# A change to a kernel

A Trainium2 kernel in raw Bass. Each change is traced through the code before it is run; then its result is given, and at the end why.

## The inputs

From the reference program:

~~~python
D_MODEL = 2048
BATCH = 1
SEQ = 256
DEPTH = 1
HEAD_DIM = 128
A_HEADS = 8
A_WIDTH = A_HEADS * HEAD_DIM
IDX_HEADS = 16
IDX_DIM = 64
TOPK_MAX = 256
B_HEADS = 4
B_WIDTH = B_HEADS * 2 * HEAD_DIM
Q_BLOCK = 128
ROPE_THETA = 10000.0
NORM_EPS = 1e-6
SUBLN_EPS = 1e-5
SPLIT_SIZES = (
    A_WIDTH, A_WIDTH, A_WIDTH, A_WIDTH,
    IDX_HEADS * IDX_DIM, IDX_DIM, IDX_HEADS,
    B_WIDTH, B_WIDTH, B_WIDTH, B_WIDTH,
    D_MODEL, D_MODEL,
)
IN_COLS = sum(SPLIT_SIZES)
kernel_name = 'hybrid_dsa_diffattn_gated_merge'
_drawn_inputs = setup_inputs
def setup_inputs(seed: int = 0) -> dict:
    key = jax.random.key(seed)
    ks = jax.random.split(key, 16)
    f32 = jnp.float32
    x = jax.random.normal(ks[0], (BATCH, SEQ, D_MODEL), f32)
    positions = jnp.broadcast_to(jnp.arange(SEQ, dtype=jnp.int32), (BATCH, SEQ))
    norm_gain = 1.0 + 0.02 * jax.random.normal(ks[1], (DEPTH, D_MODEL), f32)
    w_in = jax.random.normal(ks[2], (DEPTH, D_MODEL, IN_COLS), f32) * D_MODEL ** -0.5
    a_q_gain = 1.0 + 0.02 * jax.random.normal(ks[3], (DEPTH, HEAD_DIM), f32)
    a_k_gain = 1.0 + 0.02 * jax.random.normal(ks[4], (DEPTH, HEAD_DIM), f32)
    b_q_gain = 1.0 + 0.02 * jax.random.normal(ks[5], (DEPTH, HEAD_DIM), f32)
    b_k_gain = 1.0 + 0.02 * jax.random.normal(ks[6], (DEPTH, HEAD_DIM), f32)
    lambda_q1 = 0.1 * jax.random.normal(ks[7], (DEPTH, HEAD_DIM), f32)
    lambda_k1 = 0.1 * jax.random.normal(ks[8], (DEPTH, HEAD_DIM), f32)
    lambda_q2 = 0.1 * jax.random.normal(ks[9], (DEPTH, HEAD_DIM), f32)
    lambda_k2 = 0.1 * jax.random.normal(ks[10], (DEPTH, HEAD_DIM), f32)
    b_subln_gain = 1.0 + 0.02 * jax.random.normal(ks[11], (DEPTH, 2 * HEAD_DIM), f32)
    w_o_a = jax.random.normal(ks[12], (DEPTH, A_WIDTH, D_MODEL), f32) * A_WIDTH ** -0.5
    w_o_b = jax.random.normal(ks[13], (DEPTH, B_WIDTH, D_MODEL), f32) * B_WIDTH ** -0.5
    w_out = jax.random.normal(ks[14], (DEPTH, D_MODEL, D_MODEL), f32) * D_MODEL ** -0.5
    return {'x': x, 'positions': positions, 'norm_gain': norm_gain, 'w_in': w_in,
            'a_q_gain': a_q_gain, 'a_k_gain': a_k_gain, 'b_q_gain': b_q_gain, 'b_k_gain': b_k_gain,
            'lambda_q1': lambda_q1, 'lambda_k1': lambda_k1, 'lambda_q2': lambda_q2, 'lambda_k2': lambda_k2,
            'b_subln_gain': b_subln_gain, 'w_o_a': w_o_a, 'w_o_b': w_o_b, 'w_out': w_out}
def setup_inputs(seed=0):
    import zlib
    import numpy as np
    out = dict(_drawn_inputs(seed))
    spreads = {}
    factors = {'norm_gain': 4.18,
     'a_q_gain': 8.0,
     'a_k_gain': 8.0,
     'b_q_gain': 8.0,
     'b_k_gain': 8.0,
     'lambda_k1': 57.728,
     'lambda_q2': 7.039,
     'lambda_k2': 4.773,
     'b_subln_gain': 27.199,
     'lambda_q1': 8.0}
    for name, (base, spread) in spreads.items():
        noise = np.random.default_rng([zlib.crc32(name.encode()), seed]).standard_normal(out[name].shape)
        drawn = base * np.exp(spread * noise) if base else spread * noise
        out[name] = __import__('jax').numpy.asarray(drawn.astype(out[name].dtype))
    for name, factor in factors.items():
        out[name] = (out[name] * factor).astype(out[name].dtype)
    return out
~~~

## The kernel

This version passes the check below. Parts that the changes do not touch are left out, as marked.

~~~python
from contextlib import ExitStack
import concourse.bass as bass
from concourse import mybir
from concourse.alu_op_type import AluOpType as ALU
ACT = mybir.ActivationFunctionType
F32 = mybir.dt.float32
F32R = mybir.dt.float32r
I32 = mybir.dt.int32
P = 128
D = 2048
S = 256
LAST_PIECES = ((0, slice(0, 512)), (1, slice(0, 256)), (1, slice(256, 512)))
RT = S // P
KT = D // P
HD = 128
IDX_HEADS, IDX_DIM = 16, 64
TOPK = S // 4
A_HEADS, B_HEADS = 8, 4
NORM_EPS, SUBLN_EPS = 1e-6, 1e-5
LAMBDA_INIT = 0.2
SCALE = HD ** -0.5
IDX_SCALE = IDX_HEADS ** -0.5 * IDX_DIM ** -0.5
CW = 512
BLOCK = 32
# ... lines 25 to 31 stand in the diff
KIWI = IDX_DIM + IDX_HEADS
IDX_W = (384, 384, 256 + KIWI)
IDX_BLOCKS = tuple(w // P for w in IDX_W)
A_W = A_HEADS * HD
# ... lines 36 to 42 left out
C_QK, C_V, C_G, C_M = 3, 11, 15, 19
C_O = 27
U_O = C_O * CK
U_W = U_O + 8 * 4
# ... lines 47 to 49 left out
U_A = U_TOPK + CK
U_B = U_A + 4 * A_HEADS
# ... lines 52 to 54 left out
NEG = -1.0e30
MARK = -3.0e38
TWO_PI_1 = 6.28125
TWO_PI_2 = 0.0019350051879882812
TWO_PI_3 = 3.0199159819e-07
# ... lines 60 to 73 stand in the diff
    at = (c - C_INDEX) % 2 * CK + i
    h = at - 1 if at <= 4 else at // 2 + 1 if at % 2 == 0 else None
# ... lines 76 to 78 left out
def index_homes(c, h):
    h = h % 8
# ... lines 81 to 87 stand in the diff
    out_rows = out[0].rearrange("(r p) d -> p r d", p=P)
    with ExitStack() as ctx:
        place = [-(-nc.sbuf_base // 64) * 64]
        def sb(name, shape, dt=F32, at=None):
            size = 4
            for n in shape[1:]:
                size *= n
            offset = place[0] if at is None else at
            if at is None:
                place[0] += -(-size // 64) * 64
                assert place[0] <= nc.sbuf_usable_end, (name, place[0])
            return nc.alloc_sbuf_tensor_at(name, shape, dt, offset=offset)
        def sem(name):
            return ctx.enter_context(nc.semaphore(name))
        raw = sb("raw", [P, RING, 2, CW])
# ... lines 103 to 109 stand in the diff
        x_own = sb("x_own", [P, RT, D], at=qk_at + 4 * 24 * S)
        ogT_hi = sb("ogT_hi", [P, KT, S], F32R, at=qk_at)
        ogT_lo = sb("ogT_lo", [P, KT, S], F32R, at=qk_at + 4 * KT * S)
        QI, QA, KA, QB, KB = 0, 8, 16, 24, 32
        v_at = place[0]
        v = sb("v", [P, RT, 2 * A_W])
        v_r = sb("v_r", [P, RT, 2 * A_W], F32R, at=v_at)
        g_at = place[0]
        g = sb("g", [P, RT, 2 * A_W])
        g_r = sb("g_r", [P, RT, 2 * A_W], F32R, at=g_at)
# ... lines 120 to 123 left out
        gainT, freq = xt[:, 0:KT], xt[:, KT:X_FRONT]
# ... lines 125 to 128 left out
        def of_four(n, part, home):
            maps = home[:, :, :].rearrange("p r (j s) -> p j r s", s=CW)
            first = {0: 0, 1: 0, 2: 4, 3: 4}[(n - C_QK) // 2] + 2 * ((n - C_QK) % 2)
# ... lines 132 to 134 left out
            return home[:, at:at + 4, cols].rearrange("p (a b) s -> p a b s", b=2)
        def x_tile(k):
# ... lines 137 to 143 stand in the diff
        stage_r = sb("stage_r", [P, RT, CW], F32R, at=stage_at)
        roped_at = place[0]
        roped = sb("roped", [P, RT, CW])
        roped_r = sb("roped_r", [P, RT, CW], F32R, at=roped_at)
        swapped_at = place[0]
        swapped = sb("swapped", [P, RT, CW])
# ... lines 150 to 152 left out
        def blocks_of(t):
            return t[:, :, :].rearrange("p r (b c i) -> p c (r b) i", c=P // BLOCK, i=BLOCK)
        landing = v[:, 0, A_W:2 * A_W]
        KEPT = 8 * 16
# ... lines 157 to 163 stand in the diff
        def by_three(t):
            return t.rearrange("p b (q i) -> p b q i", i=BLOCK)
# ... lines 166 to 170 left out
        gated_home = nc.dram_tensor("gated", (4, P, RT * CW), F32, kind="Internal").ap()
# ... lines 172 to 186 left out
        probs = [work_flat[1][:, i * QB_COLS:(i + 1) * QB_COLS] for i in range(2)]
        probs_r = [roped_r[:, :, :].rearrange("p r n -> p (r n)")[:, i * QB_COLS:(i + 1) * QB_COLS] for i in range(2)]
# ... lines 189 to 202 stand in the diff
        pos_i = sb("pos_i", [P, RT], I32)
        pos_f = sb("pos_f", [P, RT])
        half = sb("half", [P, 8])
        small = sb("small", [P, 96])
        ss_x, ms_x, rstd = small[:, 0:2], small[:, 2:4], small[:, 4:6]
        ss_h, ms_h, r_h = small[:, 8:16], small[:, 16:24], small[:, 24:32]
# ... lines 209 to 214 stand in the diff
        lams = v0[:, 512:1024].rearrange("p (i d) -> p i d", i=4)
        lam_prod = v0[:, 1024:1280].rearrange("p (i d) -> p i d", i=2)
        v1 = v[:, 1, :]
        def phases(n):
            return v1[:, 64 + 128 * n:192 + 128 * n]
        ang, turns, red1, red2, red3, red4, absr, sin_t, cos_t, nsin_t = (phases(n) for n in range(10))
# ... lines 221 to 228 stand in the diff
        tab_si = g[:, 1, 128:256].rearrange("p (r d) -> p r d", r=RT)
        ps = ctx.enter_context(nc.psum_tensor("ps", [P, 8, CW], F32))
        T0, S0 = 4, 6
        x_landed = [sem(f"x_landed_{i}") for i in range(len(X_CUTS) - 1)]
        phases_landed = sem("phases_landed")
        consts_landed = sem("consts_landed")
        x_own_landed = [sem(f"x_own_landed_{r}") for r in range(RT)]
        raw_landed = [sem(f"raw_landed_{i}") for i in range(RING)]
        res_landed = sem("res_landed")
        out_landed = sem("out_landed")
        ident_ready, ident_made = sem("ident_ready"), sem("ident_made")
        causal_ready = sem("causal_ready")
        pool_wrote = sem("pool_wrote")
        hi_ready, lo_ready, unit_done = sem("hi_ready"), sem("lo_ready"), sem("unit_done")
        raw_first = [sem(f"raw_first_{i}") for i in range(EARLY)]
        hi_first, lo_first = sem("hi_first"), sem("lo_first")
        x_hi_first, x_lo_first = sem("x_hi_first"), sem("x_lo_first")
        chunk_out, tail_out = sem("chunk_out"), sem("tail_out")
        split_T, split_hi, split_lo = sem("split_T"), sem("split_hi"), sem("split_lo")
        reduced, sin_ready = sem("reduced"), sem("sin_ready")
        index_tables_ready, tables_ready = sem("index_tables_ready"), sem("tables_ready")
        lam_sums, lam_exps = sem("lam_sums"), sem("lam_exps")
        x_squares, rstd_ready = sem("x_squares"), sem("rstd_ready")
        h_squares, r_h_ready, rope_done = sem("h_squares"), sem("r_h_ready"), sem("rope_done")
        qk_turned, turned_kept, turned_back = sem("qk_turned"), sem("turned_kept"), sem("turned_back")
        qkT_ready, qk_lo_ready = sem("qkT_ready"), sem("qk_lo_ready")
        index_turns, indexT_ready, index_lo_ready = sem("index_turns"), sem("indexT_ready"), sem("index_lo_ready")
        index_kept, index_back = ([sem(f"index_{what}_{n}") for n in range(C_QK)] for what in ("kept", "back"))
        idx_scores, idx_relu, idx_added = sem("idx_scores"), sem("idx_relu"), sem("idx_added")
        scores, neg_max_ready, probs_ready = sem("scores"), sem("neg_max_ready"), sem("probs_ready")
# ... lines 259 to 351 left out
        def _(pool):
# ... lines 353 to 366 left out
            def mark(ins):
                ins.then_inc(pool_wrote, 1)
                wrote[0] = wrote[0] + 1
            def settle():
                pool.wait_ge(pool_wrote, wrote[0])
            tt, ts = nc.gpsimd.tensor_tensor, nc.gpsimd.tensor_scalar
            def root(out, mean, total, n, width, eps):
                mark(ts(mean, total, 1.0 / n, eps, ALU.mult, ALU.add))
                settle()
                return tt(out, mean, half[:, 0:width], ALU.pow)
# ... lines 377 to 397 left out
            tt(absr, turns, red1, ALU.subtract).then_inc(reduced, 1)
            pool.wait_ge(sin_ready, 2)
            mark(ts(nsin_t, sin_t, -1.0, None, ALU.mult))
            settle()
            rows = [[t[:, r * 64:(r + 1) * 64] for t in (cos_t, nsin_t, sin_t)] for r in range(RT)]
            for r, (c_r, *s_r) in enumerate(rows):
                for b in range(2):
# ... lines 405 to 412 stand in the diff
                for b in range(2):
                    half_b, other = slice(b * 64, b * 64 + 64), slice(64 - b * 64, 128 - b * 64)
                    tt(tab_c[:, :, r, half_b], gains[:, :, half_b],
                       c_r.unsqueeze(1).to_broadcast(half_shape), ALU.mult).then_inc(tables_ready, 1)
# ... lines 417 to 429 stand in the diff
                        to = index_landing[t][c * BLOCK:(c + 1) * BLOCK, :]
                        pool.dma_start(to.rearrange("j (q n) -> j q n", q=P // BLOCK), index_rows[c]
                                       ).then_inc(index_back[t], 16)
                pool.wait_ge(qk_turned, n + 1)
                pool.dma_start(turned_home, swapped[:, :, :].rearrange("p r n -> p (r n)")).then_inc(turned_kept, 16)
# ... lines 435 to 466 left out
            for n in range(3):
# ... lines 468 to 471 left out
                if n > 0:
                    pool.wait_ge(split_lo, 2 * n + 16)
                for c in range(P // BLOCK):
                    to = roped[c * BLOCK:(c + 1) * BLOCK, :, :].rearrange("j r n -> j (r n)")
                    pool.dma_start(to.rearrange("j (q n) -> j q n", q=P // BLOCK), turned_rows[c]).then_inc(turned_back, 16)
        @block.tensor
        def _(pe):
            mm = nc.tensor.matmul
            def unit(u, slot, k0, s_hi, s_lo, bank, first, last, width=CW):
                w_hi, w_lo = (t[:, slot, :, 0:width] for t in (hi, lo))
                pe.wait_ge(lo_ready, u + 1)
# ... lines 483 to 489 stand in the diff
                    ins = mm(o, a_lo, w_hi[:, j], start=False, stop=j == 1 and last)
# ... lines 491 to 516 stand in the diff
                        o = ps[:, bank, b * S + r * P:b * S + (r + 1) * P]
                        ins = nc.tensor.transpose(o.bitcast(F32R), rows(b, r), ident_r[:, :])
                ins.then_inc(split_T, 1)
            def warm_up(count):
                for _ in range(count):
# ... lines 522 to 532 stand in the diff
            with pe.Fori(0, 3) as pair:
                for turn in range(2):
# ... lines 535 to 628 left out
            def projections(n):
                for branch in range(2):
                    for i in range(4):
                        first = isinstance(n, int)
                        if i == 0 and first:
                            pe.wait_ge(chunk_out, C_O - 1 + branch)
# ... lines 635 to 647 stand in the diff
                    ins = mm(o, a_lo, hi[:, slot, j, :], start=False, stop=stop and j == 1)
                return ins
            def last_units():
# ... lines 651 to 656 left out
                for n, (r, cols) in enumerate(LAST_PIECES):
                    if n == 0:
                        continue
# ... lines 660 to 666 stand in the diff
                    ins.then_inc(last_pieces, 1)
# ... lines 668 to 670 left out
            for n in range(4):
                for i in range(CK):
# ... lines 673 to 675 left out
                        pe.wait_ge(tail_out, 6 + n + 1)
# ... lines 677 to 683 stand in the diff
            activation = nc.scalar.activation
            at = slice(0, X_FRONT + X_CUTS[1] * S)
            act.dma_start(xt[:, at], x_columns[:, at]).then_inc(x_landed[0], 16)
            def split_hi_step(t, dst, k0, bank):
                act.wait_ge(split_T, t - 21)
                activation(dst[:, bass.ds(k0, 2), :], ps[:, bank, :].rearrange("p (k s) -> p k s", k=2),
                           ACT.Copy).then_inc(split_hi, 1)
            def x_hi(t):
                for j in range(len(X_CUTS) - 1):
# ... lines 693 to 700 stand in the diff
                           ACT.Copy).then_inc((hi_first, hi_ready)[j], 1)
            def gated_hi(a, r):
                if a == 0 and r == 0:
                    act.wait_ge(heads_psum, A_HEADS + B_HEADS)
                if a >= 2 and r == 0:
                    act.wait_ge(split_lo, 8 + 2 * (a - 1))
                act.wait_ge(gated_back[a], 64)
                activation(k_tiles(ogT_hi, a, r), gated_columns(a, r), ACT.Copy).then_inc(split_hi, 1)
            def make_hi(u, slot, turn, width=CW):
                act.wait_ge(raw_landed[slot], turn * 16 + 16)
                if not isinstance(u, int) or u >= RING:
                    act.wait_ge(unit_done, u - (RING - 1))
                activation(hi[:, slot, :, 0:width], raw[:, slot, :, 0:width], ACT.Copy).then_inc(hi_ready, 1)
            def make_hi_ahead(c, i):
                width = chunk_width(c + (i + RING) // CK) if isinstance(c, int) else CW
                make_hi(c * CK + (i + RING), i % RING, c * 2 + (i // RING + 1), width)
# ... lines 717 to 729 stand in the diff
                    act.wait_ge(rope_done, n)
                width = IDX_BLOCKS[n] * P
                chunk_to(n, lambda r: stage[:, r, 0:width], width=width)
            def qk_chunk(n, bank):
                act.wait_ge(rope_done, n)
                chunk_to(n, lambda r: stage[:, r, :], bank=bank)
                act.wait_ge(chunk_out, n + 1)
                if n > C_QK:
                    act.wait_ge(turned_kept, 16 * (n - C_QK))
                for r in range(RT):
                    for h in range(4):
                        at = slice(h * HD, (h + 1) * HD)
                        j = 4 * r + h
                        ins = activation(swapped[:, r, at], stage[:, r, at], ACT.Square,
                                         accum_out=ss_h[:, j:j + 1])
                ins.then_inc(h_squares, 1)
# ... lines 746 to 755 left out
            def index_T_out(n):
                act.wait_ge(index_back[n], 64)
                first, blocks = QI + sum(IDX_BLOCKS[:n]), IDX_BLOCKS[n]
                activation(by_three(qk_hi[:, first:first + blocks, P:S]), index_columns(n, 1)[:, 0:blocks], ACT.Copy)
                ins = activation(by_three(qkT[:, first:first + blocks, 0:P]), index_columns(n, 0)[:, 0:blocks], ACT.Copy)
                if n == C_QK - 1:
                    for r in range(RT):
                        activation(ki_hi[:, r * P:(r + 1) * P].rearrange("p (q i) -> p q i", i=BLOCK),
                                   index_columns(n, r)[:, blocks], ACT.Copy)
                    ins = activation(ki_first.rearrange("p (q i) -> p q i", i=BLOCK), index_columns(n, 0)[:, blocks], ACT.Copy)
                ins.then_inc(indexT_ready, 1)
# ... lines 767 to 772 stand in the diff
                if FIRST_UNITS[u][0] == 0:
                    x_hi(FIRST_UNITS[u][1])
                if u < EARLY:
                    early_hi(u, 0)
# ... lines 777 to 806 stand in the diff
                    if i == 0:
# ... lines 808 to 814 stand in the diff
                act.wait_ge(neg_max_ready, tile + 1)
                for t, at in enumerate((slice(0, P), slice(P, QB_COLS))):
                    j = 2 * n + t
                    ins = activation(probs[buf][:, at], masked[buf][:, at], ACT.Exp, scale=SCALE,
                                     bias=neg_max[:, j:j + 1], accum_out=sum_p[:, j:j + 1])
                ins.then_inc(probs_ready, 1)
            def probsT_out(head, buf):
                act.wait_ge(probsT_psum, head + 1)
                activation(probsT[buf] if head < A_HEADS else pT_hi[buf], ps[:, T0 + buf, 0:QB_COLS], ACT.Copy).then_inc(probsT_ready, 1)
# ... lines 824 to 906 left out
        def _(dve):
            tt, stt, ts = nc.vector.tensor_tensor, nc.vector.scalar_tensor_tensor, nc.vector.tensor_scalar
            wrote = [0]
            def mark(ins):
                ins.then_inc(dve_wrote, 1)
                wrote[0] = wrote[0] + 1
            def settle():
                dve.wait_ge(dve_wrote, wrote[0])
            def split_lo_step(t, dst, src_hi, k0, bank):
                dve.wait_ge(split_hi, t + 1)
# ... lines 917 to 924 stand in the diff
                x_lo_tile(2 * t + 1).then_inc(split_lo, 1)
            def make_lo(u, slot, width=CW):
                dve.wait_ge(hi_ready, u + 1)
                tt(lo[:, slot, :, 0:width], raw[:, slot, :, 0:width], hi[:, slot, :, 0:width].bitcast(F32),
                   ALU.subtract).then_inc(lo_ready, 1)
            def make_lo_ahead(c, i):
                width = chunk_width(c + (i + RING) // CK) if isinstance(c, int) else CW
                make_lo(c * CK + (i + RING), i % RING, width)
            def rope_products(n, width, cos_of, sin_of, rows, cols=CW):
                heads, hw = cols // width, width // 2
                src, cos_out, sin_out = (t[:, :, 0:cols].rearrange("p r (h d) -> p r h d", d=width)
                                         for t in (stage, roped, swapped))
                if 0 in rows and 0 < n <= C_QK:
                    dve.wait_ge(index_turns, n)
                if 0 in rows and n > C_QK:
                    dve.wait_ge(turned_kept, 16 * (n - C_QK))
                for r in rows:
                    c_tab = cos_of(r).unsqueeze(1).to_broadcast([P, heads, width])
                    mark(tt(cos_out[:, r], src[:, r], c_tab, ALU.mult))
                    for b in range(2):
                        half_b, other = slice(b * hw, (b + 1) * hw), slice((1 - b) * hw, (2 - b) * hw)
# ... lines 946 to 963 left out
            def index_rope(n, step):
# ... lines 965 to 1002 stand in the diff
                first, blocks = sum(IDX_BLOCKS[:n]), IDX_BLOCKS[n]
                ins = tt(by_three(qi_lo[:, first:first + blocks, :]), index_columns(n, 1)[:, 0:blocks],
                         by_three(qk_hi[:, QI + first:QI + first + blocks, P:S]).bitcast(F32), ALU.subtract)
                if n == C_QK - 1:
                    for r in range(RT):
                        to, rounded = (t[:, r * P:(r + 1) * P].rearrange("p (q i) -> p q i", i=BLOCK) for t in (ki_lo, ki_hi))
# ... lines 1009 to 1021 left out
            dve.wait_ge(x_hi_first, 1)
            x_lo_tile(0).then_inc(x_lo_first, 1)
            dve.wait_ge(split_hi, 1)
            x_lo_tile(1).then_inc(split_lo, 1)
            for j in range(2):
                dve.wait_ge((hi_first, hi_ready)[j], 1)
                tt(lo[:, 0, j, 0:IDX_W[0]], raw[:, 0, j, 0:IDX_W[0]], hi[:, 0, j, 0:IDX_W[0]].bitcast(F32),
                   ALU.subtract).then_inc((lo_first, lo_ready)[j], 1)
            for u in range(1, FIRST_END):
# ... lines 1031 to 1055 stand in the diff
                    if 1 <= i <= 3:
                        norm_rope(c - 1, (c - 1 - C_QK) // 2, i - 1)
                    if i == 3:
# ... lines 1059 to 1065 stand in the diff
                dve.wait_ge(scores, tile + 1)
                for t, at in enumerate((slice(0, P), slice(P, QB_COLS))):
# ... lines 1068 to 1072 left out
                ts(neg_max[:, 2 * n:2 * n + 2], max_s[:, 2 * n:2 * n + 2], -SCALE, None,
                   ALU.mult).then_inc(neg_max_ready, 1)
# ... lines 1075 to 1200 left out
            def gate_b_and_merge(n):
                dve.wait_ge(unit_done, n * 8 + (U_O + 8))
                a_part, b_part = (m[:, :, bass.ds(n * CW + b * D, CW)] for b in range(2))
                tt(b_part, ps[:, 2:4, :], b_part, ALU.mult).then_inc(tail_out, 1)
                dve.wait_ge(tail_out, n * 2 + 2)
                tt(stage[:, :, :], a_part, b_part, ALU.add).then_inc(merged, 1)
            def turn_merged(n):
                dve.wait_ge(merged, n + 1)
                dve.wait_ge(turned_kept, 16 * n + KEPT)
                nc.vector.transpose(swapped[:, :, :].rearrange("p r n -> p (r n)"), blocks_of(stage)).then_inc(merged_turned, 1)
# ... lines 1211 to 1219 stand in the diff
                for i in range(8):
                    u = U_O + 8 * n + i
                    if 1 <= n <= 4 and i == 0:
                        gate_b_and_merge(n - 1)
                        if n < 4:
                            turn_merged(n - 1)
# ... lines 1226 to 1232 stand in the diff
                            dve.wait_ge(chunk_out, C_O)
                        gate_a(n)
# ... lines 1235 to 1271 left out
~~~

## The check

Each version is built for the chip and then run in the instruction-level simulator with its race detector on. The run must end, and the outputs must be finite and agree with the reference within bounds. A version can fail by a data race, a semaphore race, a deadlock, NaN or inf, wrong values, a read of memory that it has not written, or a refusal by the build. The simulator fills memory that was never written with NaN and refuses most reads of bytes that still belong to an earlier tile. The race detector takes semaphore waits and drains, with what follows from them, as order. Queue order serves between TensorE's matmuls and transposes, except in the row-tile case below; on another engine it does not order a compute instruction's write after an earlier compute instruction's read, whatever the distance. It also counts as data races, when nothing orders them, two engines on one PSUM bank and 32-partition quadrant, reads included; two matmuls from different row tiles of one tiling mode into one bank and quadrant; and two Pool instructions in which different Q7 cores both read or both write the same 16 partitions, the cores being counted from each operand's start partition. A wait on an engine's compute instruction covers its earlier compute instructions. Most reads of SBUF or PSUM bytes last written under another tensor's name are refused, padding included.

## Change 1, to the kernel above

~~~diff
--- before.py
+++ after.py
@@ -25,7 +25,8 @@
 X_CUTS = (0, 1, 2, 4, 6, 8, 10, 12, 14, 16)
 X_FRONT = KT + HD // 2
 EARLY = 3
-X_OWN_AFTER = ((1, 3), (1, 5), (1, 7), (2, 1))
+X_OWN_AFTER = ((2, 1), (2, 3), (2, 5), (2, 7))
+LO_STEP, LO_W = P + P // 2, P + P // 2 + P
 CK = 8
 RING = 4
 WARM_UP = 9
@@ -60,14 +61,17 @@
 ROUND = 12582912.0
 PI_BELOW = 3.1415925
 HALF_PI = 1.5707963267948966
-FIRST_UNITS = ((0, 0), (1, 0), (0, 1), (1, 1)) + tuple((c, i) for c in range(2) for i in range(2, CK))
-FIRST_END = CK + 2
+PACKED = 2
+FIRST_UNITS = tuple((c, i) for i in range(CK) for c in range(PACKED))
+FIRST_END = 2 * CK - 1
 assert IDX_W[0] == IDX_W[1]
 def chunk_end(c):
     return FIRST_END if isinstance(c, int) and c == 0 else c * CK + CK
 def chunk_width(c):
     return IDX_W[c] if c < C_QK else CW
 INDEX_CHUNKS = (C_INDEX, C_INDEX + 2)
+INDEX_OUT = ((1, 7), (2, 3), (3, 0))
+INDEX_ROPE = (2 * CK, 2 * CK + 4, 3 * CK + 1)
 def index_head(c, i):
     if not C_INDEX <= c < C_INDEX + 4:
         return None
@@ -81,7 +85,7 @@
     wide = (chunk_bank(c + 1), chunk_bank(c + 1) + 1, 4, 5)[h // 4 * 2 + h % 2]
     return (6 + h % 2, h // 2 * P), (wide, h // 2 % 2 * S)
 def chunk_bank(c):
-    return 2 * ((c + 1) % 2)
+    return 6 if c == PACKED else 2 * ((c + 1) % 2)
 def build_layer(nc, x, x_columns, positions, w_in, a_q_gain, a_k_gain, b_q_gain, b_k_gain,
                 lambda_q1, lambda_k1, lambda_q2, lambda_k2, b_subln_gain, w_o_a, w_o_b, w_out, out):
     x_rows = x[0].rearrange("(r p) d -> p r d", p=P)
@@ -103,7 +107,12 @@
         hi = sb("hi", [P, RING, 2, CW], F32R)
         lo = sb("lo", [P, RING, 2, CW], F32R)
         hT_hi = sb("hT_hi", [P, KT, S], F32R)
-        hT_lo = sb("hT_lo", [P, KT, S], F32R)
+        hT_lo_flat = sb("hT_lo", [P, KT * LO_W + P // 2], F32R)
+        hT_lo = hT_lo_flat[:, 0:KT * LO_W].rearrange("p (k n) -> p k n", n=LO_W)
+        def lo_rows(k, r):
+            return hT_lo[:, k, r * LO_STEP:r * LO_STEP + P]
+        def packed_rows(k):
+            return hT_lo[:, k, P // 2:P // 2 + P]
         qk_at = place[0]
         qkT = sb("qkT", [P, 5 * 8, S])
         qk_hi = sb("qk_hi", [P, 5 * 8, S], F32R, at=qk_at)
@@ -137,7 +146,6 @@
             return xt[:, X_FRONT + k * S:X_FRONT + (k + 1) * S]
         vb_hi = qk_hi[:, 0:8, :].rearrange("p (r b) s -> p r (b s)", r=RT)
         vb_lo = v_r[:, :, A_W:2 * A_W]
-        ident = sb("ident", [P, P])
         ident_r = sb("ident_r", [P, P], F32R)
         stage_at = place[0]
         stage = sb("stage", [P, RT, CW])
@@ -157,7 +165,7 @@
         index_home = nc.dram_tensor("index", (C_QK, P, RT * 3 * P), F32, kind="Internal").ap()
         def three_blocks(first):
             return qkT[:, first:first + 3, :].rearrange("p b s -> p (b s)")
-        index_turned = [three_blocks(at) for at in (16, 19, 24)]
+        index_turned = [three_blocks(at) for at in (16, 19, 8)]
         index_landing = [three_blocks(at) for at in (32, 35, 27)]
         def index_columns(n, r):
             return index_landing[n].rearrange("p (q r b i) -> p r b q i", q=P // BLOCK, r=RT, i=BLOCK)[:, r]
@@ -189,14 +197,16 @@
         probsT = [work_flat[2][:, i * QB_COLS:(i + 1) * QB_COLS] for i in range(2)]
         pT_hi = [swapped_r[:, :, :].rearrange("p r n -> p (r n)")[:, i * QB_COLS:(i + 1) * QB_COLS] for i in range(2)]
         rel = masked + probs
+        score_at = place[0]
         score = sb("score", [P, QB_COLS])
+        ident = sb("ident", [P, P], at=score_at)
         bias_a_at = place[0]
         bias_a = sb("bias_a", [P, QB_COLS])
         pT_lo = sb("pT_lo", [P, QB_COLS], F32R, at=bias_a_at)
         bias_b = sb("bias_b", [P, QB_COLS])
-        ki_hi = sb("ki_hi", [P, S], F32R)
         ki_lo, ki_first = g_r[:, 1, S:2 * S], g[:, 1, 2 * S:2 * S + P]
         qi_lo = g_r[:, 1, 2 * S + P:2 * S + 9 * P].rearrange("p (b s) -> p b s", s=P)
+        ki_hi = g_r[:, 1, 2 * S + 9 * P:2 * S + 11 * P]
         w_idx = sb("w_idx", [P, RT, IDX_HEADS])
         sub_gain = sb("sub_gain", [P, 2 * HD])
         top8 = sb("top8", [P, 2, 8])
@@ -209,6 +219,7 @@
         lam_s, lam_e, neg_lam = small[:, 32:34], small[:, 34:36], small[:, 36:37]
         max_s, neg_max, sum_p = small[:, 40:44], small[:, 44:48], small[:, 48:52]
         inv_p, mix = small[:, 52:56], small[:, 56:58]
+        rstd_2 = small[:, 58:60]
         ss_o, ms_o, r_o, f_o = small[:, 60:62], small[:, 62:64], small[:, 64:66], small[:, 66:68]
         v0 = v[:, 0, :]
         gains = v0[:, 0:512].rearrange("p (i d) -> p i d", i=4)
@@ -221,8 +232,7 @@
         kst = v1[:, 1408:1568].rearrange("p (r n) -> p r n", r=RT)
         k_cos = v1[:, 1568:1696].rearrange("p (r n) -> p r n", r=RT)
         k_swap = v1[:, 1696:1824].rearrange("p (r n) -> p r n", r=RT)
-        kr = v0[:, 1280:1536].rearrange("p (r n) -> p r n", r=RT)
-        kr_r = v_r[:, 0, 1280:1536].rearrange("p (r n) -> p r n", r=RT)
+        kr = v1[:, 64:320].rearrange("p (r n) -> p r n", r=RT)
         tab_c = g[:, 0, 0:1024].rearrange("p (i r d) -> p i r d", i=4, r=RT)
         tab_s = g[:, 0, 1024:2048].rearrange("p (i r d) -> p i r d", i=4, r=RT)
         tab_ci = g[:, 1, 0:128].rearrange("p (r d) -> p r d", r=RT)
@@ -405,8 +415,6 @@
                     half_b = slice(b * 32, b * 32 + 32)
                     nc.gpsimd.tensor_copy(tab_ci[:, r, half_b], c_r[:, 0:64:2]).then_inc(index_tables_ready, 1)
                     nc.gpsimd.tensor_copy(tab_si[:, r, half_b], s_r[b][:, 0:64:2]).then_inc(index_tables_ready, 1)
-            pool.wait_ge(x_squares, 1)
-            root(rstd, ms_x, ss_x, D, RT, NORM_EPS).then_inc(rstd_ready, 1)
             half_shape = [P, 4, HD // 2]
             pool.wait_ge(consts_landed, 9 * 16)
             for r, (c_r, *s_r) in enumerate(rows):
@@ -417,13 +425,19 @@
                     tt(tab_s[:, :, r, half_b], gains[:, :, other],
                        s_r[b].unsqueeze(1).to_broadcast(half_shape), ALU.mult).then_inc(tables_ready, 1)
             ts(sub_gain[:, :], sub_gain[:, :], 1.0 - LAMBDA_INIT, None, ALU.mult).then_inc(tables_ready, 1)
-            for n in range(C_QK):
-                pool.wait_ge(index_turns, n + 1)
-                pool.dma_start(index_home[n], index_turned[n]).then_inc(index_kept[n], 16)
+            pool.wait_ge(x_squares, RT)
+            root(rstd, ms_x, ss_x, D, RT, NORM_EPS).then_inc(rstd_ready, 1)
+            def keep_index(t):
+                pool.wait_ge(index_turns, t + 1)
+                pool.dma_start(index_home[t], index_turned[t]).then_inc(index_kept[t], 16)
+            keep_index(0)
+            keep_index(1)
             for n in range(8):
                 pool.wait_ge(h_squares, n + 1)
                 root(r_h, ms_h, ss_h, HD, 8, NORM_EPS).then_inc(r_h_ready, 1)
-                for t in range(C_QK if n == 0 else 0):
+                if n == 1:
+                    keep_index(2)
+                for t in range(C_QK if n == 1 else 0):
                     pool.wait_ge(index_kept[t], 16)
                     index_rows = index_home[t].rearrange("(q j) (c n) -> c j q n", j=BLOCK, c=P // BLOCK)
                     for c in range(P // BLOCK):
@@ -483,7 +497,7 @@
                 order = [(j, r) for j in range(2) for r in range(RT)]
                 for j, r in order:
                     a_hi = s_hi[:, k0 + j, r * P:(r + 1) * P]
-                    a_lo = s_lo[:, k0 + j, r * P:(r + 1) * P]
+                    a_lo = s_lo(k0 + j, r)
                     o = ps[:, bank + r, 0:width]
                     mm(o, a_hi, w_hi[:, j], start=first and j == 0, stop=False)
                     mm(o, a_hi, w_lo[:, j], start=False, stop=False)
@@ -491,26 +505,29 @@
                 ins.then_inc(unit_done, 1)
             def early_unit(u):
                 c, unit_k = FIRST_UNITS[u]
-                def products(stationary, moving, j, first=False, last=False):
-                    for r in range(RT):
-                        ins = mm(ps[:, chunk_bank(c) + r, 0:IDX_W[0]], stationary[:, 2 * unit_k + j, r * P:(r + 1) * P],
-                                 moving[:, u % RING, j, 0:IDX_W[0]], start=first, stop=last)
-                    return ins
+                bank = chunk_bank(c)
+                o_0, o_1 = ps[:, bank, 0:IDX_W[0]], ps[:, bank + 1, 0:IDX_W[0]]
                 for j in range(2):
+                    k, w_hi = 2 * unit_k + j, hi[:, u % RING, j, 0:IDX_W[0]]
+                    first = unit_k == 0 and j == 0
                     pe.wait_ge(hi_first if j == 0 and u < EARLY else hi_ready, u + 1)
-                    pe.wait_ge(x_hi_first if j == 0 and u == 0 else split_hi, unit_k + 1)
-                    products(hT_hi, hi, j, first=unit_k == 0 and j == 0)
+                    pe.wait_ge(x_hi_first if j == 0 and u == 0 else split_hi, 2 if j == 0 and u == 0 else unit_k + 1)
+                    mm(o_1, hT_hi[:, k, P:S], w_hi, start=first, stop=False)
                     pe.wait_ge(x_lo_first if j == 0 and u == 0 else split_lo, unit_k + 1)
-                    products(hT_lo, hi, j)
+                    mm(o_1, lo_rows(k, 1), w_hi, start=False, stop=False)
+                    mm(o_0, packed_rows(k), w_hi, start=first, stop=False)
                 for j in range(2):
+                    k, w_lo = 2 * unit_k + j, lo[:, u % RING, j, 0:IDX_W[0]]
+                    last = unit_k == CK - 1 and j == 1
                     pe.wait_ge(lo_first if j == 0 and u == 0 else lo_ready, u + 1)
-                    ins = products(hT_hi, lo, j, last=unit_k == CK - 1 and j == 1)
+                    mm(o_1, hT_hi[:, k, P:S], w_lo, start=False, stop=last)
+                    ins = mm(o_0, packed_rows(k), w_lo, start=False, stop=last)
                 ins.then_inc(unit_done, 1)
             def w_in_unit(c, i, bank, width=CW):
                 if not isinstance(c, int) or c >= 2:
-                    if i == 0:
+                    if i == 0 and not (isinstance(c, int) and c == PACKED):
                         pe.wait_ge(chunk_out, c - 1)
-                    unit(c * CK + i, i % RING, 2 * i, hT_hi, hT_lo, bank, i == 0, i == CK - 1, width)
+                    unit(c * CK + i, i % RING, 2 * i, hT_hi, lo_rows, bank, i == 0, i == CK - 1, width)
             def transpose_step(rows, bank):
                 for b in range(2):
                     for r in range(RT):
@@ -522,11 +539,8 @@
                     mm(ps[:, S0 + 1, 0:P], zeros, zeros, start=True, stop=True)
             zeros = nc.const_aps.tensor(0.0, [P, P], F32)
             warm_up(WARM_UP)
-            for u, (c, i) in enumerate(FIRST_UNITS):
-                if u < FIRST_END:
-                    early_unit(u)
-                else:
-                    unit(u, u % RING, 2 * i, hT_hi, hT_lo, chunk_bank(1), False, i == CK - 1, IDX_W[1])
+            for u in range(len(FIRST_UNITS)):
+                early_unit(u)
             for c in range(2, C_QK + 2):
                 for i in range(CK):
                     w_in_unit(c, i, chunk_bank(c), chunk_width(c))
@@ -635,13 +649,14 @@
                             pe.wait_ge(split_lo, 8 + 4 * (branch + 1))
                         if i == 0 and not first:
                             pe.wait_ge(tail_out, n * 2 + (branch - 1))
-                        unit(n * 8 + (U_O + 4 * branch + i), i, 8 * branch + 2 * i, ogT_hi, ogT_lo, 2 * branch,
+                        unit(n * 8 + (U_O + 4 * branch + i), i, 8 * branch + 2 * i, ogT_hi,
+                             lambda k, r: ogT_lo[:, k, r * P:(r + 1) * P], 2 * branch,
                              i == 0, i == 3)
             def row_products(i, r, stop):
                 u, slot = U_END - CK + i, i % RING
                 pe.wait_ge(lo_ready, u + 1)
                 for j in range(2):
-                    a_hi, a_lo = (t[:, 2 * i + j, r * P:(r + 1) * P] for t in (hT_hi, hT_lo))
+                    a_hi, a_lo = hT_hi[:, 2 * i + j, r * P:(r + 1) * P], lo_rows(2 * i + j, r)
                     o = ps[:, 2 + r, :]
                     mm(o, a_hi, hi[:, slot, j, :], start=False, stop=False)
                     mm(o, a_hi, lo[:, slot, j, :], start=False, stop=False)
@@ -660,7 +675,7 @@
                     o = ps[:, S0 + n - 1, cols]
                     for j in range(2):
                         k = KT - 2 + j
-                        a_hi, a_lo = (t[:, k, r * P:(r + 1) * P] for t in (hT_hi, hT_lo))
+                        a_hi, a_lo = hT_hi[:, k, r * P:(r + 1) * P], lo_rows(k, r)
                         mm(o, a_hi, hi[:, slot, j, cols], start=j == 0, stop=False)
                         mm(o, a_hi, lo[:, slot, j, cols], start=False, stop=False)
                         ins = mm(o, a_lo, hi[:, slot, j, cols], start=False, stop=j == 1)
@@ -677,7 +692,7 @@
                     if n == 0 and i in (0, 4, 6, 7):
                         pe.wait_ge(split_lo, {0: 20, 4: 22, 6: 23, 7: 24}[i])
                     if n < 3 or i < CK - RING:
-                        unit(U_W + CK * n + i, i % RING, 2 * i, hT_hi, hT_lo, 2 * (n % 2), i == 0, i == CK - 1)
+                        unit(U_W + CK * n + i, i % RING, 2 * i, hT_hi, lo_rows, 2 * (n % 2), i == 0, i == CK - 1)
             last_units()
         @block.scalar
         def _(act):
@@ -693,8 +708,11 @@
                     if X_CUTS[j] == 2 * t:
                         act.wait_ge(x_landed[j], 16)
                 for k in (2 * t, 2 * t + 1):
+                    x_hi_again(k)
                     ins = activation(hT_hi[:, k, :], x_tile(k), ACT.Copy, scale=gainT[:, k:k + 1])
                 ins.then_inc(split_hi, 1)
+            def x_hi_again(k):
+                return activation(hT_lo[:, k, P:LO_STEP], x_tile(k)[:, P // 2:P], ACT.Copy, scale=gainT[:, k:k + 1])
             def early_hi(u, j):
                 act.wait_ge((raw_first[u], raw_landed[u])[j], 16)
                 activation(hi[:, u, j, 0:IDX_W[0]], raw[:, u, j, 0:IDX_W[0]],
@@ -717,13 +735,14 @@
             def chunk_to(c, dst, func=ACT.Copy, bank=None, width=CW):
                 bank = chunk_bank(c) if bank is None else bank
                 act.wait_ge(unit_done, chunk_end(c))
+                if isinstance(c, int) and c < PACKED:
+                    activation(swapped[P // 2:P, 0, 0:width], ps[0:P // 2, bank, 0:width], func)
                 for r in range(RT):
                     own = isinstance(c, int) and c < C_QK
                     ins = activation(dst(r), ps[:, bank + r, 0:width], func, scale=1.0 if own else rstd[:, r:r + 1])
                 if isinstance(c, int) and c == C_QK - 1:
                     for r in range(RT):
-                        ins = activation(kst[:, r, :], ps[:, bank + r, width:width + KIWI], func,
-                                         scale=rstd[:, r:r + 1])
+                        ins = activation(kst[:, r, :], ps[:, bank + r, width:width + KIWI], func)
                 ins.then_inc(chunk_out, 1)
             def index_chunk(n):
                 if n > 0:
@@ -767,6 +786,8 @@
             early_hi(0, 0)
             act.wait_ge(x_landed[0], 16)
             act.wait_ge(x_landed[1], 16)
+            x_hi_again(0).then_inc(x_hi_first, 1)
+            x_hi_again(1)
             activation(hT_hi[:, 1, :], x_tile(1), ACT.Copy, scale=gainT[:, 1:2]).then_inc(split_hi, 1)
             early_hi(0, 1)
             for u in range(1, FIRST_END):
@@ -777,30 +798,24 @@
                     early_hi(u, 1)
                 else:
                     make_hi(u, u % RING, u // RING, IDX_W[0])
-            for i in range(FIRST_END - RING, CK):
-                if i == CK - 1:
-                    act.wait_ge(reduced, 1)
-                    activation(sin_t, ang, ACT.Sin).then_inc(sin_ready, 1)
-                    activation(cos_t, absr, ACT.Sin, scale=-1.0, bias=HALF_PI).then_inc(sin_ready, 1)
-                make_hi_ahead(0, i)
             for c in range(1, C_QK + 2):
-                for i in range(CK):
-                    if c == 2 and i in (2, 4):
-                        r = (i - 2) // 2
+                for i in range(FIRST_END - RING - CK if c == 1 else 0, CK):
+                    if (c, i) == (1, 4):
+                        act.wait_ge(reduced, 1)
+                        activation(sin_t, ang, ACT.Sin).then_inc(sin_ready, 1)
+                        activation(cos_t, absr, ACT.Sin, scale=-1.0, bias=HALF_PI).then_inc(sin_ready, 1)
+                    if c == C_QK and i in (1, 4):
+                        r = i // 4
                         act.wait_ge(x_own_landed[r], 2 * 16)
-                        junk = qkT[:, 8 * r:8 * (r + 1), :].rearrange("p a b -> p (a b)")
-                        ins = activation(junk, x_own[:, r, :], ACT.Square, accum_out=ss_x[:, r:r + 1])
-                        if r == RT - 1:
-                            ins.then_inc(x_squares, 1)
-                    if c == 1 and i == 2:
-                        index_chunk(0)
-                    if (c, i) == (3, 0):
+                        act.wait_ge(x_squares, r)
+                        junk = qkT[:, 0:8, :].rearrange("p a b -> p (a b)")
+                        activation(junk, x_own[:, r, :], ACT.Square, accum_out=ss_x[:, r:r + 1]).then_inc(x_squares, 1)
+                    if (c, i) in INDEX_OUT:
+                        index_chunk(INDEX_OUT.index((c, i)))
+                    if (c, i) == (C_QK + 1, 0):
                         act.wait_ge(rstd_ready, 1)
-                    if c >= 2 and i == 0:
-                        if c <= C_QK:
-                            index_chunk(c - 1)
-                        else:
-                            qk_chunk(c - 1, chunk_bank(c - 1))
+                    if c > C_QK and i == 0:
+                        qk_chunk(c - 1, chunk_bank(c - 1))
                     make_hi_ahead(c, i)
             for c in range(C_QK + 2, C_V):
                 for i in range(CK):
@@ -808,7 +823,7 @@
                         qk_chunk(c - 1, chunk_bank(c - 1))
                     if i == 2:
                         qkT_out(c - 2)
-                    if c == C_QK + 2 and 3 <= i <= 5:
+                    if c == C_QK + 3 and 3 <= i <= 5:
                         index_T_out(i - 3)
                     make_hi_ahead(c, i)
             def exps(tile, buf, n):
@@ -917,8 +932,9 @@
                 tt(dst[:, bass.ds(k0, 2), :], ps[:, bank, :].rearrange("p (k s) -> p k s", k=2),
                    src_hi[:, bass.ds(k0, 2), :].bitcast(F32), ALU.subtract).then_inc(split_lo, 1)
             def x_lo_tile(k):
-                return stt(hT_lo[:, k, :], x_tile(k), gainT[:, k:k + 1], hT_hi[:, k, :].bitcast(F32),
-                           ALU.mult, ALU.subtract)
+                to = hT_lo_flat[:, k * LO_W:k * LO_W + 2 * LO_STEP].rearrange("p (r n) -> p r n", r=RT)[:, :, 0:P]
+                x_k, rounded = (t.rearrange("p (r n) -> p r n", r=RT) for t in (x_tile(k), hT_hi[:, k, :].bitcast(F32)))
+                return stt(to, x_k, gainT[:, k:k + 1], rounded, ALU.mult, ALU.subtract)
             def x_lo(t):
                 dve.wait_ge(split_hi, t + 1)
                 x_lo_tile(2 * t)
@@ -965,38 +981,45 @@
                 if step == 0:
                     dve.wait_ge(index_tables_ready, 4 * RT)
                     dve.wait_ge(chunk_out, n + 1)
+                    if n < PACKED:
+                        upper = stage[P // 2:P, 0, 0:IDX_BLOCKS[n] * P]
+                        mark(tt(upper, upper, swapped[P // 2:P, 0, 0:IDX_BLOCKS[n] * P], ALU.add))
+                        settle()
                     rope_products(n, IDX_DIM, lambda r: tab_ci[:, r, :], lambda r: tab_si[:, r, :], range(RT),
                                   IDX_BLOCKS[n] * P)
-                if n == C_QK - 1 and step == 0:
-                    mark(tt(k_cos, kst[:, :, 0:IDX_DIM], tab_ci, ALU.mult))
-                    for b in range(2):
-                        half_b, other = slice(b * 32, b * 32 + 32), slice(32 - b * 32, 64 - b * 32)
-                        mark(tt(k_swap[:, :, half_b], kst[:, :, other], tab_si[:, :, half_b], ALU.mult))
-                    dve.wait_ge(rstd_ready, 1)
-                    for r in range(RT):
-                        mark(ts(w_idx[:, r, :], kst[:, r, IDX_DIM:KIWI], rstd[:, r:r + 1], IDX_SCALE,
-                                ALU.mult, ALU.mult))
-                if n == C_QK - 1 and step == 1:
-                    settle()
-                    for b in range(2):
-                        mark(tt(kr[:, :, b * IDX_DIM:(b + 1) * IDX_DIM], k_cos, k_swap, ALU.add))
-                if step == 1:
+                else:
                     rope_sum(IDX_BLOCKS[n] * P)
+            def turned_by_row_tile(n):
+                return index_turned[n].rearrange("p (c r b i) -> p r c b i", c=P // BLOCK, r=RT, i=BLOCK)
             def index_turn(n):
                 dve.wait_ge(rope_done, n + 1)
                 if n == 0:
                     dve.wait_ge(split_lo, 8)
-                if n == C_QK - 1:
-                    dve.wait_ge(x_squares, 1)
-                    settle()
-                to = index_turned[n].rearrange("p (c r b i) -> p r c b i", c=P // BLOCK, r=RT, i=BLOCK)
                 for r in range(RT):
                     src = roped[:, r, 0:IDX_BLOCKS[n] * P].rearrange("p (b c i) -> p c b i", c=P // BLOCK, i=BLOCK)
-                    ins = nc.vector.transpose(to[:, r, :, 0:IDX_BLOCKS[n]], src)
-                if n == C_QK - 1:
-                    for r in range(RT):
-                        src = kr[:, r, :].rearrange("p (c i) -> p c i", i=BLOCK)
-                        ins = nc.vector.transpose(to[:, r, :, IDX_BLOCKS[n]], src)
+                    ins = nc.vector.transpose(turned_by_row_tile(n)[:, r, :, 0:IDX_BLOCKS[n]], src)
+                if n < C_QK - 1:
+                    ins.then_inc(index_turns, 1)
+                else:
+                    mark(ins)
+            def index_key():
+                dve.wait_ge(rstd_ready, 1)
+                mark(stt(rstd_2, rstd, IDX_SCALE, rstd, ALU.mult, ALU.mult))
+                for r in range(RT):
+                    own = rstd[:, r:r + 1]
+                    mark(stt(k_cos[:, r], kst[:, r, 0:IDX_DIM], own, tab_ci[:, r], ALU.mult, ALU.mult))
+                    for b in range(2):
+                        half_b, other = slice(b * 32, b * 32 + 32), slice(32 - b * 32, 64 - b * 32)
+                        mark(stt(k_swap[:, r, half_b], kst[:, r, other], own, tab_si[:, r, half_b], ALU.mult, ALU.mult))
+                settle()
+                for r in range(RT):
+                    mark(ts(w_idx[:, r, :], kst[:, r, IDX_DIM:KIWI], rstd_2[:, r:r + 1], None, ALU.mult))
+                for b in range(2):
+                    mark(tt(kr[:, :, b * IDX_DIM:(b + 1) * IDX_DIM], k_cos, k_swap, ALU.add))
+                settle()
+                for r in range(RT):
+                    src = kr[:, r, :].rearrange("p (c i) -> p c i", i=BLOCK)
+                    ins = nc.vector.transpose(turned_by_row_tile(C_QK - 1)[:, r, :, IDX_BLOCKS[-1]], src)
                 ins.then_inc(index_turns, 1)
             def index_lo_out(n):
                 dve.wait_ge(indexT_ready, n + 1)
@@ -1031,25 +1054,25 @@
                 if FIRST_UNITS[u][0] == 0:
                     x_lo(FIRST_UNITS[u][1])
                 make_lo(u, u % RING, IDX_W[0])
-            for i in range(FIRST_END - RING, CK):
-                make_lo_ahead(0, i)
             for c in range(1, C_QK + 2):
-                for i in range(CK):
+                for i in range(FIRST_END - RING - CK if c == 1 else 0, CK):
                     if c == 4 and i == 4:
                         dve.wait_ge(consts_landed, 9 * 16)
                         mark(tt(lam_prod[:, 0], lams[:, 0], lams[:, 1], ALU.mult))
                         mark(tt(lam_prod[:, 1], lams[:, 2], lams[:, 3], ALU.mult))
                         settle()
                         nc.vector.reduce_sum(lam_s, lam_prod, axis=mybir.AxisListType.X).then_inc(lam_sums, 1)
-                    start = {1: 4, 2: 2}.get(c, 1)
-                    if c <= C_QK and i in (start, start + 1):
-                        index_rope(c - 1, i - start)
+                    for n, at in enumerate(INDEX_ROPE):
+                        if c * CK + i - at in (0, 1):
+                            index_rope(n, c * CK + i - at)
+                        if c * CK + i - at == 2:
+                            index_turn(n)
+                    if (c, i) == (C_QK + 1, 6):
+                        index_key()
                     if c == C_QK + 1 and 1 <= i <= 3:
                         norm_rope(c - 1, 0, i - 1)
                     if c == C_QK + 1 and i == 3:
                         turn(c - 1)
-                    if c <= C_QK and i == start + 2:
-                        index_turn(c - 1)
                     make_lo_ahead(c, i)
             for c in range(C_QK + 2, C_V):
                 for i in range(CK):
@@ -1059,7 +1082,7 @@
                         turn(c - 1)
                     if i == 4:
                         qk_lo_out(c - 2)
-                    if c == C_QK + 2 and i >= 5:
+                    if c == C_QK + 3 and i >= 5:
                         index_lo_out(i - 5)
                     make_lo_ahead(c, i)
             def masked_max(buf, bank, bias, n, tile):
@@ -1211,9 +1234,17 @@
             def merged_lo(n):
                 for r in range(RT):
                     dve.wait_ge(split_hi, n * 2 + (17 + r))
-                    to, rounded = (t[:, n * 4:n * 4 + 4, r * P:(r + 1) * P].rearrange("p b (q i) -> p b q i", i=BLOCK)
-                                   for t in (hT_lo, hT_hi))
+                    to, rounded = (t[:, n * 4:n * 4 + 4, at:at + P].rearrange("p b (q i) -> p b q i", i=BLOCK)
+                                   for t, at in ((hT_lo, r * LO_STEP), (hT_hi, r * P)))
                     tt(to, merged_columns(r), rounded.bitcast(F32), ALU.subtract).then_inc(split_lo, 1)
+            def last_merged_lo(half):
+                dve.wait_ge(split_hi, 23 + half)
+                k = 12 + 2 * half
+                for r in range(RT):
+                    columns = ps[:, T0 + half, :].rearrange("p (k r s) -> p k r s", k=2, r=RT)[:, :, r]
+                    ins = tt(hT_lo[:, k:k + 2, r * LO_STEP:r * LO_STEP + P], columns,
+                             hT_hi[:, k:k + 2, r * P:(r + 1) * P].bitcast(F32), ALU.subtract)
+                ins.then_inc(split_lo, 1)
             def tail_lo_ahead(n, i):
                 make_lo(n * 8 + (U_O + i + RING), i % RING)
             for n in range(8):
@@ -1226,7 +1257,7 @@
                     if 2 <= n <= 4 and i == 2:
                         merged_lo(n - 2)
                     if n == 4 and i in (2, 3):
-                        split_lo_step(20 + i, hT_lo, hT_hi, 8 + 2 * i, T0 + i - 2)
+                        last_merged_lo(i - 2)
                     if n < 4 and i == 4:
                         if n == 0:
                             dve.wait_ge(gates_ready, 6)
~~~

### Trace

1. Hunks, in order.
- Constants: `X_OWN_AFTER` moves. `LO_STEP` = 192 and `LO_W` = 320 are new.
- `FIRST_UNITS` alternates chunks 0 and 1, with `FIRST_END` = 15. `INDEX_OUT` and `INDEX_ROPE` = (16, 20, 25) are new.
- `chunk_bank(2)` becomes 6.
- `hT_lo` is widened, with `lo_rows` and `packed_rows`.
- `ident` moves onto `score`, `index_turned[2]` to block 8, `ki_hi` into `g`, `kr` into `v1`. `rstd_2` is new.
- Pool: the rstd root moves later, and `keep_index(2)` moves to n == 1.
- PE: `early_unit` is packed, and `x_hi_first` is awaited at 2.
- ACT: `x_hi_again`, a partition-shifted copy into `swapped`, squares moved to c = 3, index outputs moved.
- DVE: strided `x_lo_tile`, an add for the packed half, `index_turn` split from the new `index_key`, `last_merged_lo`.

2. Widened `hT_lo`. Tile k holds lo rows of r = 0 at 0..127, a hi copy of rows 64..127 at 128..191, and lo rows of r = 1 at 192..319. `x_lo_tile` takes 384 columns from k*320; for k = 15 that ends at 5184, exactly `KT * LO_W + P // 2`. The r = 1 part starts at 192. The slice 0:128 leaves the hi copy alone. Bounds hold. Growth is 4352 bytes, against 1536 freed by `ident` and `ki_hi`; the total cannot be formed from the printed lines.

3. Packed products. `packed_rows(k)` is 64..191: lo of rows 64..127, then hi of the same rows. Bank row 0 gets lo products on partitions 0..63 and hi products on 64..127. Are rows 0..63 needed? TOPK = 64, so row i < 64 has at most 64 causal keys and keeps all of them; finite filler is harmless there. The key chunk 2 is not packed. The sum is `tt(upper, upper, swapped[P // 2:P, ...], ALU.add)`, with both inputs starting at partition 64. The pieces agree arithmetically.

4. Units. u = 14 is (0, 7) and u = 15 is (1, 7), so `chunk_end(0)` = 15 and `chunk_end(1)` = 16 are right. ACT's c = 1 loop starts at i = 15-4-8 = 3: `make_hi(15, 3, 3)`, then i = 4 gives `make_hi(16, 0, 4)`. Slots and turns match u % 4 and u // 4. Bank 6 for chunk 2 has only PE warm-ups in bank 7 before it. Chunk 3 on bank 0 waits `chunk_out` 2, which covers chunk 1. No conflict there.

5. Index outputs against ropes. ACT (1, 7) runs `index_chunk(0)`, waiting `unit_done` 15; the preceding `make_hi(18)` already waited 15. DVE at (2, 0) waits `chunk_out` 1, which has been issued. ACT (2, 3) waits `rope_done` 1, produced by DVE at (2, 1). DVE (2, 4) waits `chunk_out` 2. ACT (3, 0) waits `rope_done` 2 from DVE (2, 5). DVE (3, 1) waits `chunk_out` 3. This chain moves.

6. Squares. Both write the same junk region; `act.wait_ge(x_squares, r)` orders the second behind the first, and Pool waits `x_squares` at RT = 2. That closes.

7. `x_hi_first`. ACT's printed prologue writes only tile 1 of `hT_hi`; `x_hi` runs for later pairs. So tile 0 is written by code left out, seemingly on another engine, which increments `x_hi_first` once. ACT now adds `x_hi_again(0).then_inc(x_hi_first, 1)`, while DVE still has `dve.wait_ge(x_hi_first, 1)` before `x_lo_tile(0)`. Can ACT's increment meet that wait? ACT waits only on raw and x landings, so apparently yes: a possible semaphore race, with the other increment unseen. PE's wait for 2 is sound.

8. `index_turns`. Previously each `index_turn(n)` incremented it, so it stood at 3 after n = 2. Now `if n < C_QK - 1: ins.then_inc(index_turns, 1)`, else `mark(ins)`. The third increment comes at the end of `index_key`, called at `(c, i) == (C_QK + 1, 6)`, that is (4, 6). By hand on DVE: `index_turn(0)` at 18 = (2, 2) gives 1. `index_turn(1)` at 22 = (2, 6) gives 2. `index_turn(2)` at 27 = (3, 3) gives none.

9. Who waits for 3 before (4, 6)? The unchanged `rope_products` has `if 0 in rows and 0 < n <= C_QK: dve.wait_ge(index_turns, n)`. `index_rope` calls it with n up to 2, so the case n = C_QK = 3 is for `norm_rope`. In the same DVE loop, `if c == C_QK + 1 and 1 <= i <= 3: norm_rope(c - 1, 0, i - 1)` runs at (4, 1)..(4, 3) with n = 3. The body of `norm_rope` is left out, but the `<= C_QK` bound and the `n > C_QK` branch on `turned_kept` fit no other caller.

10. Follow it. DVE reaches that wait somewhere in (4, 1)..(4, 3) with `index_turns` at 2. The only remaining increment is in `index_key`, three or more trips later on the same DVE program. DVE cannot pass its own wait. `make_lo_ahead` stops, `lo_ready` stalls, PE stalls on it, and ACT stalls on `unit_done`. Pool waits too: its `qk_turned` wait for n = 0 needs `turn(3)` at (4, 3), and `keep_index(2)` needs `index_turns` 3. No other engine raises the semaphore.

11. Remaining places. `index_turned[2]` now covers blocks 8..10, where QA lies. `qkT_out(3)` at (5, 2) may need `index_kept[2]`; its waits are left out. `kr` overlies `ang` and `turns`, whose readers precede `rstd_ready` through Pool. `rstd_2` uses small[58:60], free between `mix` (56:58) and `ss_o` (60:62). `kst` is now raw: keys take one rstd and weights take rstd², the product the old code formed. `last_merged_lo` uses k = 12 and 14 with the new row offsets, matching `8 + 2 * i` for i = 2, 3.

12. Weighing. The self-wait on `index_turns` holds on every schedule, given the printed bound in `rope_products`. The shared `x_hi_first` count comes earlier in time but depends on a producer that is not printed. The certain stall ranks first: the run is expected to stop with DVE waiting for `index_turns` ≥ 3. The semaphore race on `x_hi_first` is the second possibility.

Verdict before the run: it deadlocks (chance of passing: 6 in 100).

### Result

The version failed with a semaphore race.

~~~text
SemaphoreRace: DVE (I-5864) waits for semaphore $131 x_hi_first >= 1, which can be met by DVE (I-5862) (incremented it to 1) and also by Activation (I-4557) (incremented it to 2): on hardware the wait may pass after either.
~~~

## Trying a fix

Step 7 found it: DVE I-5862 and Activation I-4557 both raise `x_hi_first`, so I-5864 must count both. Steps 8 to 10 show the same slip on `index_turns`: its third increment moved, its DVE wait stayed. There `settle()` covers the marked transpose instead.

~~~diff
--- before.py
+++ after.py
@@ -951,6 +951,8 @@
                 src, cos_out, sin_out = (t[:, :, 0:cols].rearrange("p r (h d) -> p r h d", d=width)
                                          for t in (stage, roped, swapped))
-                if 0 in rows and 0 < n <= C_QK:
+                if 0 in rows and 0 < n < C_QK:
                     dve.wait_ge(index_turns, n)
+                if 0 in rows and n == C_QK:
+                    settle()
                 if 0 in rows and n > C_QK:
                     dve.wait_ge(turned_kept, 16 * (n - C_QK))
@@ -1043,5 +1045,5 @@
             dve.wait_ge(x_landed[0], 16)
             ts(hT_hi[:, 0, :], x_tile(0), gainT[:, 0:1], None, ALU.mult).then_inc(x_hi_first, 1)
-            dve.wait_ge(x_hi_first, 1)
+            dve.wait_ge(x_hi_first, 2)
             x_lo_tile(0).then_inc(x_lo_first, 1)
             dve.wait_ge(split_hi, 1)
~~~

At 2 the wait counts both increments, and Activation reaches its own without waiting on DVE. `settle()` orders the writes of `roped` after `index_turn(2)`, whose last transpose is marked, without needing `index_key`. The main risk is a fault hidden so far: `index_turned[2]` now lies on blocks 8 to 10, which `qkT_out(3)` likely writes while the copy to `index_home` may still read them. The space total is also unseen. Chance of passing: 52 in 100.

The patched version failed with a data race.

~~~text
RaceCondition: Single-core race (core 0)
WRITE(qk_hi_55) without proper synchronization with prior op READ(qkT_54) that updates None to 16, but this WRITE only waited on None >= 0. The prior op is SDMA packets on SWDGE queue 0 (qPoolDynamic) engines 0,1,2,3,4,5,6,7,8,9,10,11,12,13,14,15 (#7 on engine 0).
Prior Instruction I-871 :  PL DMACopy wait:S[index_turns]>=3 out=[dt.float32@index_set+196608:[[768, 128], [1, 768]]] in=[dt.float32@qkT_54_set+2048:[[10240, 128], [1, 768]]] queue=qPoolDynamic mode=Copy oob_is_err=True cce_op=AluOpType.bypass single_packet=False ant_dge_precooked=False  update:S[index_kept_2]+=16
Current Instruction I-4786 : ACT Activation wait:S[turned_back]>=64 out=[dt.float32r@qk_hi_55_set+2176:[[10240, 128], [256, 4], [1, 128]]] in=[dt.float32@v_59_set+1152:[[4096, 128], [32, 4], [256, 4], [1, 32]], 0, 1, 0] func=ActivationFunctionType.Copy 
~~~

### A second try, on top of the first

The run no longer reports `x_hi_first`, and its Pool instruction waits for `index_turns` >= 3; another fault now shows. Pool I-871 is `keep_index(2)`: it reads 768 columns of `qkT` from 2048, thus blocks 8 to 10, and raises `index_kept_2` by 16. Activation I-4786 writes `qk_hi` from 2176 = 8 * 256 + 128, four blocks from block 8, having waited only for `turned_back` >= 64. That is likely `qkT_out(3)`, called at (5, 2). The change moved `index_turned[2]` from block 24 to 8, so this early writer now meets the copy. A wait for `index_kept[2]` at 16 before that call supplies the order. Its later calls write other blocks, and `index_T_out` already waits for `index_back`, which follows the kept copies.

~~~diff
--- before.py
+++ after.py
@@ -823,4 +823,6 @@
                         qk_chunk(c - 1, chunk_bank(c - 1))
                     if i == 2:
+                        if c == C_QK + 2:
+                            act.wait_ge(index_kept[C_QK - 1], 16)
                         qkT_out(c - 2)
                     if c == C_QK + 3 and 3 <= i <= 5:
~~~

The copy completes before Activation writes block 8. No cycle shows: Pool needs `h_squares` 2, raised at (5, 0), and `index_turns` 3, from DVE at (4, 6), both earlier than the new wait. I-871 preceded I-4786 in the failing run, so Pool does not depend on that write. Remaining risks are later overlaps among the moved landings, `ki_hi` in `g` or `ident` on `score`, whose left-out users the run has not reached. Chance of passing: 70 in 100.

The patched version passed the check.

The last two runs differ only in the wait for `index_kept`, so they bear out that wait by itself; the two waits of the first try were only run together, and no version was run on a chip. The count of 2 removes the semaphore race, but `x_lo_tile(0)` reads nothing that `x_hi_again(0)` writes, so it orders DVE behind more than it needs, `x_landed[1]` included. "must count both" is too strong: a semaphore of Activation's own would do. "Its later calls write other blocks" guesses at the left-out body of `qkT_out`, as does naming it the writer.

## Why change 1 failed

By the check's rule, a wait for at least a count races with an increment that it did not count, that can meet it in place of a counted one, and that is ordered neither after the wait nor after the increments it counted. Before the change `x_hi_first` had DVE's increment alone.

The second fault is a write after a DMA's read. The writer has to be ordered after the DMA's completion, and `turned_back` >= 64 reports other copies. Before the change `index_turned[2]` lay at block 24, away from this early write.

On a chip, ACT's increment could release DVE while its own write of `hT_hi` tile 0 is unfinished. The Vector engine page says its drain does not make a same-engine read-after-write safe, so `x_lo_tile(0)` could subtract a stale tail. Harm is possible; not run.

The trace in hindsight. Step 7 found the reported fault, and step 12 demoted it because the other producer was not printed. Yet the unchanged `dve.wait_ge(x_hi_first, 1)` and PE's new wait for 2, with a single new increment on ACT, already imply a second increment elsewhere. Step 12 itself noted that this place comes earlier in time, and the first unit is met long before DVE's loop reaches (4, 1).

The stall of steps 8 to 10 was never run: the first try mended it together with the reported race, and its run got as far as Pool's copy behind `index_turns` at 3. That the wait would have stalled rests on the left-out body of `norm_rope`. Step 11 named the right place for the second fault, blocks 8 to 10 and `index_kept[2]`, but left it open; the run of the first try bore it out.

To carry over. When a change adds an increment to an existing semaphore, list every wait on it that does not count the new increment, and check that the new increment is ordered after that wait or after the increments it counts; a raised count at one waiter does not protect the others.
